# A change to a kernel

A Trainium2 kernel in Tile for eight cores. Each change is traced through the code before it is run; then its result is given, and at the end why.

## The inputs

From the reference program:

~~~python
D_MODEL = 1024
BATCH = 1
SEQ = 2048
DEPTH = 1
CHUNK = 64
Q_BLOCK = 128
EPS = 1e-6
MASK_VALUE = -1e30
MIN_FORGET = 1e-6
D_MIX = D_MODEL
S5_WIDTH = D_MIX // 4
DIFF_WIDTH = 3 * D_MIX // 8
HGRN_WIDTH = D_MIX - S5_WIDTH - DIFF_WIDTH
S5_GROUP = 16
S5_GROUPS = S5_WIDTH // S5_GROUP
S5_STATE = 64
S5_DT_MIN = 1e-3
S5_DT_MAX = 1e-1
DIFF_HEADS = 6
DIFF_VDIM = DIFF_WIDTH // DIFF_HEADS
DIFF_QKDIM = DIFF_VDIM // 2
HGRN_HEADS = 6
HGRN_DIM = HGRN_WIDTH // HGRN_HEADS
D_FF = 2816
CONV_WIDTH = 3
IN_SIZES = (S5_WIDTH,
            DIFF_WIDTH, DIFF_WIDTH, DIFF_WIDTH,
            HGRN_WIDTH, HGRN_WIDTH, HGRN_WIDTH, HGRN_WIDTH)
D_IN = sum(IN_SIZES)
kernel_name = "hybrid_s5_diffattn_hgrn2_convffn"
_first_inputs = setup_float32
_narrow_inputs = setup_float32
~~~

The reference program's inputs, by name, type and shape, before any split over the cores:

~~~text
x: bfloat16 [1, 2048, 1024]
norm_mix_g: bfloat16 [1, 1024]
w_in: bfloat16 [1, 1024, 2944]
s5_lambda_re: bfloat16 [1, 16, 64]
s5_lambda_im: bfloat16 [1, 16, 64]
s5_log_step: bfloat16 [1, 16]
s5_b_re: bfloat16 [1, 16, 64, 16]
s5_b_im: bfloat16 [1, 16, 64, 16]
s5_c_re: bfloat16 [1, 16, 16, 64]
s5_c_im: bfloat16 [1, 16, 16, 64]
s5_d: bfloat16 [1, 256]
s5_w_glu: bfloat16 [1, 256, 256]
diff_lambda_q1: bfloat16 [1, 32]
diff_lambda_k1: bfloat16 [1, 32]
diff_lambda_q2: bfloat16 [1, 32]
diff_lambda_k2: bfloat16 [1, 32]
diff_subln_g: bfloat16 [1, 64]
hgrn_lb_logits: bfloat16 [1, 384]
hgrn_norm_g: bfloat16 [1, 64]
w_out: bfloat16 [1, 1024, 1024]
norm_ffn_g: bfloat16 [1, 1024]
w_up: bfloat16 [1, 1024, 2816]
w_gate: bfloat16 [1, 1024, 2816]
conv_w: bfloat16 [1, 3, 2816]
conv_b: bfloat16 [1, 2816]
w_down: bfloat16 [1, 2816, 1024]
final_norm_g: bfloat16 [1024]
~~~

## The kernel

This version passes the check below. Parts that the changes do not touch are left out, as marked.

~~~python
import math
import ml_dtypes
import numpy as np
from concourse import mybir
import concourse.bass as bass
BF = mybir.dt.bfloat16
F32 = mybir.dt.float32
I32 = mybir.dt.int32
U16 = mybir.dt.uint16
ACT = mybir.ActivationFunctionType
ALU = mybir.AluOpType
AX = mybir.AxisListType
NC = 8
D = 1024
EPS = 1e-6
H = 6
C_U, C_Q, C_K, C_V = 0, 256, 640, 1024
C_HQ, C_HF, C_HI, C_HG = 1408, 1792, 2176, 2560
KW = H * 256
VW = H * 65
VX = 2 * VW + H
NT = 22
SLOPES = [2.0 ** (-8.0 * (i + 1) / H) for i in range(H)]
LEVELS = [64, 32, 16, 8]
def bf16(v):
    import struct
    u = struct.unpack("<I", struct.pack("<f", v))[0]
    u = (u + 0x7FFF + ((u >> 16) & 1)) & 0xFFFF0000
    return struct.unpack("<f", struct.pack("<I", u))[0]
M29 = 2.0 ** 29
TBW = 2060 - 768 + 64
ZO = TBW
KMC = 2 * VW
def core_tables():
# ... lines 35 to 39 left out
    for c in range(NC):
# ... lines 41 to 43 left out
        R = np.maximum(j[None, :] - i[:, None], 0).astype(np.float64)
# ... lines 45 to 96 left out
def input_shard_spec():
    ax = ("core_a", "core_b", "hbm")
    return {
        "s5_lambda_re": (None, ax, None),
        "s5_lambda_im": (None, ax, None),
        "s5_log_step": (None, ax),
        "s5_b_re": (None, ax, None, None),
        "s5_b_im": (None, ax, None, None),
        "s5_c_re": (None, ax, None, None),
        "s5_c_im": (None, ax, None, None),
    }
def kernel(tc, ins, outs):
    nc = tc.nc
    V, A, G, T, S = nc.vector, nc.scalar, nc.gpsimd, nc.tensor, nc.sync
# ... lines 111 to 117 left out
    with es:
# ... lines 119 to 124 left out
        def p1(name, shape, dt=F32):
            return ps1.tile(shape, dt, name=name, tag="p1")
        def p2(name, shape, dt=F32):
            return ps2.tile(shape, dt, name=name, tag="p2")
        def p3(name, shape, dt=F32):
            return ps3.tile(shape, dt, name=name, tag="p3")
        pa = p1
# ... lines 132 to 138 left out
        KN = 69
        A.preload_act_table_set("natural_log_exp_and_others")
        xc = mid.tile([128, 2, D], BF, name="xc")
# ... lines 142 to 150 left out
        hgt = pin.enter_context(tc.sbuf_pool(name="hgt", bufs=1, side="right"))
        xs = wip.tile([128, 2, D], BF, name="xs", tag="xs")
        tbf = cst.tile([128, TBW], BF, name="tbf")
        tf32 = cst.tile([128, 16], F32, name="tf32")
        rows1 = cst.tile([8, 128], BF, name="rows1")
        rows1d = cst.tile([2, 128], BF, name="rows1d")
        rows2 = cst.tile([96, 128], BF, name="rows2")
        def wtile(src, pool=None, after=None):
            t = (pool or wst).tile([128, 8, 256], BF, name="w", tag="w")
            if after is not None:
                G.tensor_copy(t[:, 0, 0:2], after)
            S.dma_start(out=t[:], in_=src)
            return t
        wi = {}
        def load_wi(j):
            n = min(256, 2944 - 256 * j)
            t = wst.tile([128, 8, 256], BF, name="w", tag="w")
            S.dma_start(out=t[:, :, 0:n], in_=w_in[0, :, 256 * j:256 * j + n].rearrange("(k p) f -> p k f", p=128))
            wi[j] = t
# ... lines 170 to 172 left out
        A.dma_start(out=rows1[0:8, :], in_=ins["norm_mix_g"][0, :].rearrange("(a b) -> a b", b=128))
# ... lines 174 to 176 left out
        A.dma_start(out=xs[:], in_=xv[bass.ds(pid, 1), :, :].rearrange("o (g p) d -> p (o g) d", p=128))
        for j in (1, 7, 8, 6, 10, 11, 9, 0):
            load_wi(j)
        sK = wip.tile([128, KW], BF, name="sK")
        sV = wip.tile([128, VX], BF, name="sV")
        kK = kvp.tile([128, NC, KW], BF, name="kK")
        kV = kvp.tile([128, NC, VX], BF, name="kV")
# ... lines 184 to 189 left out
        ident = tbf[:, 0:128]
# ... lines 191 to 197 left out
        Mk = cst.tile([128, H, 128], BF, name="Mk")
# ... lines 199 to 201 left out
        kvv = wip.tile([128, KN], F32, name="kvv")
        G.iota(kvv[:, 0:5], [[1, 5]], base=0, channel_multiplier=0, allow_small_or_imprecise_dtypes=True)
        G.iota(kvv[:, 5:69], [[4, 64]], base=4, channel_multiplier=0, allow_small_or_imprecise_dtypes=True)
        ABx = wip.tile([128, 2, 4, 32], BF, name="ABx")
        CAx = wip.tile([128, 2, 8, 32], BF, name="CAx")
        G.memset(ABx[:], 0.0)
        G.memset(CAx[:], 0.0)
        s5p = wip.tile([128, 3], BF, name="s5p")
# ... lines 210 to 213 left out
        braw = wip.tile([128, 2, 16], BF, name="braw")
        craw = wip.tile([32, 2, 64], BF, name="craw")
# ... lines 216 to 218 left out
        lamv = cst.tile([128, 4, 32], BF, name="lamv")
        sublng = cst.tile([128, 64], BF, name="sublng")
        hnorm = cst.tile([128, 64], BF, name="hnorm")
        wglu = cst.tile([128, 2, 256], BF, name="wglu")
        pc1 = cst.tile([128, 10], F32, name="pc1")
        pc2 = cst.tile([128, 96], F32, name="pc2")
# ... lines 225 to 229 left out
        mhalf = cst.tile([128, 16], F32, name="mhalf")
        V.memset(mhalf[:], -0.5)
        def rms_scale(dst, ss, n, width):
            V.tensor_scalar(ss, ss, 1.0 / width, EPS, op0=ALU.mult, op1=ALU.add)
            G.tensor_tensor(dst, ss, mhalf[:, 0:n], op=ALU.pow)
        epsc = cst.tile([128, 1], F32, name="epsc")
        V.memset(epsc[:], EPS)
        def rms_act(dst, ss, width):
            A.activation(ss, ss, ACT.Ln, scale=1.0 / width, bias=epsc[:])
            A.activation(dst, ss, ACT.Exp, scale=-0.5)
        def norm_transpose(xt, gcol, dst, pool):
            ss = sm.tile([128, 2], F32, name="ss")
            rr = sm.tile([128, 2], F32, name="rr")
# ... lines 243 to 246 left out
            xnt = pool.tile([128, 2, D], BF, name="xnt", tag="xnt", bufs=1)
# ... lines 248 to 253 left out
        hT = wip.tile([128, 8, 256], BF, name="hT")
        hsT = wip.tile([128, 8, 256], BF, name="hsT", tag="hsT")
        norm_transpose(xc, gmix, lambda g: hT[:, :, g * 128:(g + 1) * 128], wip)
        def proj_fm(col, src, n=256):
            j, o = col // 256, col % 256
            p = p1("pf", [128, 256])
            for k in range(8):
                T.matmul(p[:], lhsT=wi[j][:, k, o:o + 128], rhs=src[:, k, :], start=(k == 0), stop=(k == 7))
            return p
        def proj_tm(col, g, src, n=384):
            p = p1("ptm", [128, n])
            c0 = col
            while c0 < col + n:
                j, o = c0 // 256, c0 % 256
                m = min(256 - o, col + n - c0)
                for k in range(8):
                    T.matmul(p[:, c0 - col:c0 - col + m], lhsT=src[:, k, g * 128:(g + 1) * 128], rhs=wi[j][:, k, o:o + m],
                             start=(k == 0), stop=(k == 7))
                c0 += m
            return p
# ... lines 274 to 276 left out
        Qa = kvp.tile([128, H, 256], BF, name="Qa")
# ... lines 278 to 290 left out
        sq = hgt.tile([128, KW], BF, name="sqk", tag="dl", bufs=2)
        A.activation(sq[:], sK[:], ACT.Square)
        kn = sm.tile([128, H], F32, name="kn")
        pk1 = p2("pk1", [128, 1024])
        pk2 = p2("pk2", [128, 512])
        for n in range(3):
            T.matmul(pk1[:, n * 512:(n + 1) * 512] if n < 2 else pk2[:], lhsT=E1, rhs=sq[:, n * 512:(n + 1) * 512], start=True, stop=True)
        V.tensor_reduce(kn[:, 0:4], pk1[:].rearrange("p (h t) -> p h t", t=256), axis=AX.X, op=ALU.max)
        V.tensor_reduce(kn[:, 4:6], pk2[:].rearrange("p (h t) -> p h t", t=256), axis=AX.X, op=ALU.max)
# ... lines 300 to 313 left out
        G.dma_start(out=hnorm[:], in_=ins["hgrn_norm_g"][0, :].partition_broadcast(128))
        norm_transpose(xs, gmix, lambda g: hsT[:, :, g * 128:(g + 1) * 128], wip)
        scale = 32.0 ** -0.5
        for i in range(3):
            p = proj_fm(C_Q + 128 * i, hsT)
            for r in range(4):
                h, c = (4 * i + r) // 2, r % 2
                if r < 2:
                    V.tensor_scalar(Qa[64 * c:64 * c + 32, h, :], p[32 * r:32 * r + 32, :], scale, None, op0=ALU.mult)
                else:
                    A.mul(Qa[64 * c:64 * c + 32, h, :], p[32 * r:32 * r + 32, :], scale)
        s5f = wip.tile([128, 3], F32, name="s5f")
        V.tensor_copy(s5f[:], s5p[:])
        lre, lim = s5f[:, 0:1], s5f[:, 1:2]
        SBW, SFW = 640, 131
        s5s = hgp.tile([128, SBW], BF, name="s5s")
        s5t = hgp.tile([128, SFW], F32, name="s5t")
        s5sa = hgp.tile([128, NC, SBW], BF, name="s5sa")
        s5ta = hgp.tile([128, NC, SFW], F32, name="s5ta")
        def w1(name, shape, dt=F32):
            return wip.tile(shape, dt, name=name)
        def tt(o, a, b, op):
            V.tensor_tensor(o, a, b, op=op)
# ... lines 337 to 342 left out
        def wrap(t, n, nm):
            ti_ = w1("wi" + nm, [128, n], I32)
            tf_ = w1("wf" + nm, [128, n])
            V.tensor_copy(ti_[:], t)
            V.tensor_copy(tf_[:], ti_[:])
            tt(t, t, tf_[:], ALU.subtract)
            V.tensor_scalar(tf_[:], t, 0.5, None, op0=ALU.is_gt)
            tt(t, t, tf_[:], ALU.subtract)
            V.tensor_scalar(tf_[:], t, -0.5, None, op0=ALU.is_lt)
            tt(t, t, tf_[:], ALU.add)
# ... lines 353 to 366 left out
        sq = hgt.tile([128, KW], BF, name="sqq", tag="dl", bufs=2)
        qn = wip.tile([128, KW], BF, name="qn", tag="xnt")
        A.activation(sq[:], Qa[:].rearrange("p h t -> p (h t)"), ACT.Square)
        tiny = cst.tile([128, 1], F32, name="tiny")
        V.memset(tiny[:], 1e-30)
        pk1 = p2("pk1", [128, 1024])
        pk2 = p2("pk2", [128, 512])
        for n in range(3):
            T.matmul(pk1[:, n * 512:(n + 1) * 512] if n < 2 else pk2[:], lhsT=Eq, rhs=sq[:, n * 512:(n + 1) * 512], start=True, stop=True)
        for n in range(3):
            qnf = hgt.tile([128, 512], F32, name="qnf", tag="dl", bufs=2)
            A.activation(qnf[:], pk1[:, n * 512:(n + 1) * 512] if n < 2 else pk2[:], ACT.Ln, bias=tiny[:])
            A.activation(qn[:, n * 512:(n + 1) * 512], qnf[:], ACT.Exp, scale=0.5)
        pw = w1("pw", [128, 2, 6])
# ... lines 381 to 399 left out
        def cmul(ore, oim, are, aim, bre, bim, t):
            V.tensor_tensor(ore, are, bre, op=ALU.mult)
            V.tensor_tensor(t, aim, bim, op=ALU.mult)
            V.tensor_tensor(ore, ore, t, op=ALU.subtract)
            V.tensor_tensor(oim, are, bim, op=ALU.mult)
            V.tensor_tensor(t, aim, bre, op=ALU.mult)
            V.tensor_tensor(oim, oim, t, op=ALU.add)
# ... lines 407 to 409 left out
        Cc = w1("Cc", [128, 2, 16])
        p = p2("ct", [64, 2, 32], BF)
        for i in range(2):
            T.transpose(p[:, i], craw[:, i], ident[0:32, 0:32])
        V.tensor_copy(Cc[0:64], p[:, :, 0:16])
        V.tensor_copy(Cc[64:128], p[:, :, 16:32])
        AB = w1("AB", [128, 2, 4, 16])
        CA = w1("CA", [128, 2, 5, 16])
# ... lines 418 to 422 left out
        for e in range(2):
            pp = slice(64 * e, 64 * e + 64)
            cc_ = slice(16 * e, 16 * e + 16)
            V.tensor_copy(ABx[pp, :, :, cc_], AB[pp])
            V.tensor_copy(CAx[pp, 0, 3:8, cc_], CA[pp, 0])
            V.tensor_scalar(CAx[pp, 1, 3:8, cc_], CA[pp, 1], -1.0, None, op0=ALU.mult)
        V.tensor_copy(s5s[:, 384:640].rearrange("p (i r c) -> p i r c", i=2, r=4), CAx[:, :, 4:8, :])
        p = p2("wbt", [128, 2, 128], BF)
        for i in range(2):
            T.transpose(p[:, i], ABx[:, i].rearrange("p k c -> p (k c)"), ident)
        V.tensor_copy(s5s[:, 0:256], p[:].rearrange("p i n -> p (i n)"))
        p = p2("tpt", [128, 128])
        for k in range(4):
            for i in range(2):
# ... lines 437 to 444 left out
        def maxpass(h, Rm, Qbd, Z):
            mx = sm.tile([128, 4], F32, name="mx")
            Cht = wip.tile([128, 1024], F32, name="Ch", tag="xs")
            Ch = Cht[:, 0:512]
            G.tensor_scalar(Ch, Rm[:, 0:512], -2.0 * SLOPES[h], None, op0=ALU.mult)
            mp = sm.tile([128, 4, 2], F32, name="mp")
            for u in (3, 2, 1, 0):
                for b0 in range(0, u + 1, 2):
                    nbk = min(2, u + 1 - b0)
                    p = p2("sm", [128, 1024])
                    for bi in range(nbk):
                        r = b0 + bi
                        T.matmul(p[:, bi * 512:(bi + 1) * 512].rearrange("p (r t) -> p r t", r=2), lhsT=Qbd[:, h % 3, u],
                                 rhs=kK[:, 2 * r:2 * r + 2, h * 256:(h + 1) * 256], start=True, stop=True)
                    npl = nbk - 1 if b0 + nbk == u + 1 else nbk
                    if npl > 0:
                        V.tensor_reduce(mp[:, u, 0:1] if b0 == 0 else mp[:, u, 1:2], p[:, 0:512 * npl], axis=AX.X, op=ALU.max)
                    if u == 3 and b0 == 2:
                        V.tensor_tensor(mp[:, u, 0:1], mp[:, u, 0:1], mp[:, u, 1:2], op=ALU.max)
                    if npl < nbk:
                        V.tensor_tensor_reduce(p[:, 512 * npl:512 * nbk], p[:, 512 * npl:512 * nbk], Ch, 1.0,
                                               -3e38 if u == 0 else mp[:, u, 0:1], op0=ALU.add, op1=ALU.max,
                                               accum_out=mx[:, u:u + 1])
            V.tensor_scalar(mx[:], mx[:], -1.0, None, op0=ALU.mult)
            V.tensor_copy(Z[:, h, :, 4], mx[:])
            V.tensor_tensor(Z[:, h, :, 5], mx[:], Z[:, h, :, 4], op=ALU.subtract)
            p = p2("ra", [128, 2, 512])
            for c in range(2):
                for u in range(4):
                    T.matmul(p[64 * c + 32:64 * c + 64, c, u * 64:(u + 1) * 64], lhsT=Z[64 * c:64 * c + 64, h, u],
                             rhs=ident[64 * c:64 * c + 64, 64 * c:64 * c + 64], start=True, stop=True)
            for c in range(2):
                b = 64 * c + 32
                V.tensor_copy(Qa[b:b + 32, h, :], p[b:b + 32, c, 0:256])
        kmx = sm.tile([128, H], F32, name="kmx")
        V.tensor_reduce(kmx[:], kV[:, :, KMC:KMC + H].rearrange("p r h -> p h r"), axis=AX.X, op=ALU.max)
        V.tensor_scalar(kmx[:], kmx[:], 0.25, None, op0=ALU.mult)
        half = cst.tile([128, H], F32, name="half")
        V.memset(half[:], 0.5)
        G.tensor_tensor(kmx[:], kmx[:], half[:], op=ALU.pow)
        pk = wip.tile([128, H, 256], BF, name="pk", tag="hsT")
# ... lines 486 to 488 left out
        uq = wip.tile([128, H, 256], BF, name="uq", tag="xs")
# ... lines 490 to 492 left out
        Qaf = Qa[:].rearrange("p h t -> p (h t)")
        pk1 = p2("pk1", [128, 1024])
        pk2 = p2("pk2", [128, 512])
        gp = sm.tile([128, 4], F32, name="gp")
        for n in range(3):
            o_ = pk1[:, n * 512:(n + 1) * 512] if n < 2 else pk2[:]
            T.matmul(o_, lhsT=Es, rhs=pkf[:, n * 512:(n + 1) * 512], start=True, stop=False)
            T.matmul(o_, lhsT=Ia, rhs=Qaf[:, n * 512:(n + 1) * 512], start=False, stop=True)
        for o_, a, b in ((pk1[:], 0, 1024), (pk2[:], 1024, 1536)):
            for c in range(2):
                q32 = slice(64 * c + 32, 64 * c + 64)
                V.scalar_tensor_tensor(Qaf[q32, a:b], uqf[q32, a:b], -1.0, o_[q32, :], op0=ALU.mult, op1=ALU.add)
            V.tensor_tensor_reduce(o_, uqf[:, a:b], o_, 1.0, 0.0, op0=ALU.add, op1=ALU.max,
                                   accum_out=gp[:, a // 1024:a // 1024 + 1])
        V.tensor_tensor(gp[:, 2:3], gp[:, 0:1], gp[:, 1:2], op=ALU.max)
        fl = sm.tile([128, 1], BF, name="fl")
        V.tensor_scalar(fl[:], gp[:, 2:3], 66.0, None, op0=ALU.is_gt)
        onec = cst.tile([128, 1], BF, name="onec")
        V.memset(onec[:], 1.0)
        pfl = p2("pfl", [1, 1])
        T.matmul(pfl[:], lhsT=fl[:], rhs=onec[:], start=True, stop=True)
        fli = sm.tile([1, 1], I32, name="fli")
        V.tensor_copy(fli[:], pfl[:])
        def kblk(c, h, j):
            return kK[64 * c:64 * c + 64, j // 2, h * 256 + (j % 2) * 128:h * 256 + (j % 2) * 128 + 128]
        def vblk(h, j):
            o = (j % 2) * VW + h * 65
            return kV[:, j // 2, o:o + 65]
        PDs = [atp.tile([128, 2, 2, 8, 128], BF, name="PD%d" % i, bufs=1) for i in range(2)]
        for t in PDs:
# ... lines 523 to 525 left out
        with tc.If(unsafe > 0):
            if True:
                Rm = wip.tile([128, 1024], F32, name="Rm", tag="hsT")
                S.dma_start(out=Rm[:, 0:512], in_=rmd[bass.ds(pid, 1), :, :].rearrange("o p f -> p (o f)"))
                Zt = atp.tile([128, 768], BF, name="Zt", tag="PF")[:]
                S.dma_start(out=Zt, in_=bfd[:, ZO:ZO + 768])
                Z = Zt.rearrange("p (h u m) -> p h u m", h=H, u=4)
                Qb = [(atp, wip)[i].tile([128, 3, 4, 128], BF, name="Qb%d" % i, tag=("PF", "xnt")[i]) for i in range(2)]
# ... lines 534 to 543 left out
        ff = hgt.tile([128, 3, 256], F32, name="ff", tag="dl", bufs=2)
        kk = wip.tile([128, 3, 256], BF, name="kk", tag="sV")
        qq = wip.tile([128, 3, 256], BF, name="qq", tag="sK")
        vv = hgp.tile([128, 2, 384], BF, name="vv")
        sg = hgp.tile([128, 2, 384], BF, name="sg")
# ... lines 549 to 553 left out
        lf = hgt.tile([128, 3, 256], F32, name="lf", tag="dl", bufs=2)
        A.activation(lf[:], ff[:], ACT.Ln, bias=1.0)
        fo = hgt.tile([128, 768], BF, name="fo", tag="el", bufs=2)
        A.activation(fo[:], lf[:].rearrange("p i t -> p (i t)"), ACT.Exp, scale=-1.0)
        G.tensor_tensor(kk[:].rearrange("p i t -> p (i t)"), ff[:].rearrange("p i t -> p (i t)"), fo[:], op=ALU.mult)
        bb = hgt.tile([128, 3, 256], F32, name="bb")
        ones = cst.tile([128, 1], F32, name="ones")
# ... lines 561 to 569 left out
        for src in (qq, sg):
            sf_ = src[:].rearrange("p a b -> p (a b)")
            e1 = hgt.tile([128, 768], BF, name="e1", tag="el", bufs=2)
            e2 = hgt.tile([128, 768], F32, name="e2", tag="dl", bufs=2)
            e3 = hgt.tile([128, 768], BF, name="e3", tag="el", bufs=2)
# ... lines 575 to 580 left out
        for g in range(2):
            p = proj_tm(C_HI, g, hT)
            V.tensor_copy(vv[:, g], p[:])
        uT = hgp.tile([128, 2, 256], BF, name="uT")
        for i in range(2):
            p = proj_fm(C_U + 128 * i, hT)
            V.tensor_copy(uT[:, i], p[:])
        STW = 3 * 64 + 3 + 16
        st = hgp.tile([128, STW], F32, name="st")
        sta = hgp.tile([128, NC, STW], F32, name="sta")
# ... lines 591 to 594 left out
        m20 = cst.tile([128, 1], F32, name="m20")
        V.memset(m20[:], -29.0 * math.log(2.0))
        SM = hgp.tile([128, 2, 3, 2, 128], BF, name="SM")
        SB = hgp.tile([128, 2, 3, 128], BF, name="SB")
        def scores(lh, rh, li):
            for e in range(2):
                hp = slice(64 * e, 64 * e + 64)
                for i0, ni in ((0, 2), (2, 1)):
                    p = p1("hs", [128, 4, 128])
                    for i in range(i0, i0 + ni):
                        for g in range(2):
                            ts_ = slice(g * 128, (g + 1) * 128)
                            T.matmul(p[:, (i - i0) * 2 + g], lhsT=lh[hp, i, ts_], rhs=rh[hp, i, ts_], start=True, stop=True)
                    o_ = SM[:, e, i0:i0 + ni].rearrange("p i g t -> p (i g) t")
                    m_ = hm[:, li].unsqueeze(1).to_broadcast([128, 2 * ni, 128])
                    if li == 4:
                        V.tensor_tensor(o_, p[:, 0:2 * ni], m_, op=ALU.mult)
                    elif li <= 1:
                        hf = LEVELS[li]
                        for q0 in range(0, 128, 2 * hf):
                            A.copy(o_[q0:q0 + hf, :, q0 + hf:q0 + 2 * hf], p[q0:q0 + hf, 0:2 * ni, q0 + hf:q0 + 2 * hf])
                    else:
                        V.copy_predicated(o_, m_.bitcast(U16), p[:, 0:2 * ni])
        dl = hgt.tile([128, 768], F32, name="dl", tag="dl", bufs=2)
        bv = bbf.rearrange("p (n b) -> p n b", b=8)
        G.tensor_tensor(dl[:].rearrange("p (n b) -> p n b", b=8), bv, bv[:, :, 3:4].to_broadcast([128, 96, 8]), op=ALU.subtract)
        XD = hgt.tile([128, 3, 256], BF, name="XD", tag="X", bufs=2)
        XQ = hgt.tile([128, 3, 256], BF, name="XQ", tag="X", bufs=2)
        el = hgt.tile([128, 768], BF, name="el", tag="el", bufs=2)
        A.activation(el[:], dl[:], ACT.Exp, bias=m20[:])
        V.tensor_tensor(XQ[:].rearrange("p i t -> p (i t)"), el[:], qqf, op=ALU.mult)
        el = hgt.tile([128, 768], BF, name="el", tag="el", bufs=2)
        A.activation(el[:], dl[:], ACT.Exp, scale=-1.0)
        V.tensor_tensor(XD[:].rearrange("p i t -> p (i t)"), el[:], kkf, op=ALU.mult)
        scores(XD, XQ, 4)
        qe = hgp.tile([128, 3, 256], BF, name="qe")
        el = hgt.tile([128, 768], BF, name="el", tag="el", bufs=2)
        A.activation(el[:], bbf, ACT.Exp)
        V.tensor_tensor(qe[:].rearrange("p i t -> p (i t)"), el[:], qqf, op=ALU.mult)
        ke = hgt.tile([128, 3, 256], BF, name="ke", tag="X", bufs=2)
        el = hgt.tile([128, 768], BF, name="el", tag="el", bufs=2)
# ... lines 636 to 638 left out
        keT = hgt.tile([128, 2, 384], BF, name="keT", tag="el", bufs=2)
        for g in range(2):
            p = p1("ket", [128, 384], BF)
            for i in range(3):
                T.transpose(p[:, i * 128:(i + 1) * 128], ke[:, i, g * 128:(g + 1) * 128], ident)
            V.tensor_copy(keT[:, g], p[:])
        for i in range(3):
            p = p1("send", [128, 128])
            for g in range(2):
                T.matmul(p[:], lhsT=keT[:, g, i * 128:(i + 1) * 128], rhs=vv[:, g, i * 128:(i + 1) * 128],
                         start=(g == 0), stop=(g == 1))
            for e in range(2):
                V.tensor_copy(st[64 * e:64 * e + 64, i * 64:(i + 1) * 64], p[64 * e:64 * e + 64, 64 * e:64 * e + 64])
        U = hgp.tile([128, 8, 64], BF, name="U")
# ... lines 653 to 657 left out
        for i in range(2):
            for q in range(8):
                T.matmul(Xp[i][:, q], lhsT=s5sa[:, q, i * 128:(i + 1) * 128], rhs=U[:, q], start=True, stop=True)
        cph, sph = s5ta[:, :, 0:64], s5ta[:, :, 64:128]
        zin = hgp.tile([128, 2, 8, 64], F32, name="zin")
        zt = wip.tile([128, 2, 8, 64], F32, name="zt", tag="xs")
# ... lines 664 to 669 left out
        r4 = hgp.tile([128, 8, 64], F32, name="r4")
        V.tensor_copy(r4[:], s5ta[:, :, 128:129].to_broadcast([128, 8, 64]))
        V.memset(r4[:, :, 0:1], 0.0)
        zz = wip.tile([128, 2, 8, 64], F32, name="zz", tag="hsT")
# ... lines 674 to 677 left out
        te = hgt.tile([128, 8], F32, name="te")
# ... lines 679 to 683 left out
        for li, hf in enumerate([128] + LEVELS):
            B = 2 * hf
            nb = 768 // B
            dl = hgt.tile([128, 768], F32, name="dl", tag="dl", bufs=2)
            el = hgt.tile([128, 768], BF, name="el", tag="el", bufs=2)
            X = hgt.tile([128, 3, 256], BF, name="X", tag="X", bufs=2)
            bv = bbf.rearrange("p (n b) -> p n b", b=B)
            dv = dl[:].rearrange("p (n b) -> p n b", b=B)
            ev = el[:].rearrange("p (n b) -> p n b", b=B)
            xv_ = X[:].rearrange("p i t -> p (i t)").rearrange("p (n b) -> p n b", b=B)
            ref = bv[:, :, hf - 1:hf].to_broadcast([128, nb, hf])
            G.tensor_tensor(dv[:, :, 0:hf], ref, bv[:, :, 0:hf], op=ALU.subtract)
            G.tensor_tensor(dv[:, :, hf:B], bv[:, :, hf:B], ref, op=ALU.subtract)
            A.activation(el[:], dl[:], ACT.Exp)
            V.tensor_tensor(xv_[:, :, 0:hf], ev[:, :, 0:hf], kkf.rearrange("p (n b) -> p n b", b=B)[:, :, 0:hf], op=ALU.mult)
            V.tensor_tensor(xv_[:, :, hf:B], ev[:, :, hf:B], qqf.rearrange("p (n b) -> p n b", b=B)[:, :, hf:B], op=ALU.mult)
            if li == 0:
                for e in range(2):
                    hp = slice(64 * e, 64 * e + 64)
                    p = p1("h128", [128, 3, 128])
                    for i in range(3):
                        T.matmul(p[:, i], lhsT=X[hp, i, 0:128], rhs=X[hp, i, 128:256], start=True, stop=True)
                    A.copy(SB[:, e], p[:])
            else:
                scores(X, X, li - 1)
        pt = p1("pt2", [128, 98], BF)
        T.transpose(pt[:, 0:96], rows2[:], ident[0:96, 0:96])
        V.tensor_copy(pc2[:], pt[:, 0:96])
        pt = p1("pt3", [128, 2, 4], BF)
        T.transpose(pt[:, 0, 0:2], rows1d[:], ident[0:2, 0:2])
        V.tensor_copy(pc1[:, 8:10], pt[:, 0, 0:2])
        wof = []
        for k2 in range(4):
            t = wst.tile([128, 2, D], BF, name="w", tag="w")
            S.dma_start(out=t[:], in_=ins["w_out"][0, 256 * k2:256 * k2 + 256, :].rearrange("(k p) f -> p k f", p=128))
            wof.append(t)
        S.dma_start(out=wglu[:], in_=ins["s5_w_glu"][0].rearrange("(k p) f -> p k f", p=128))
        def wff_src(i):
            nm = ("w_up", "w_gate")[i % 2]
            return ins[nm][0, :, (i // 2) * 256:(i // 2 + 1) * 256].rearrange("(k p) f -> p k f", p=128)
        wfs = [wtile(wff_src(i)) for i in range(5)]
        sub8 = cst.tile([128, 64], F32, name="sub8")
        V.tensor_scalar(sub8[:], sublng[:], 0.8, None, op0=ALU.mult)
        mixT = atp.tile([128, 8, 256], BF, name="mixT", bufs=1)
        lam = cst.tile([128, 8], F32, name="lam")
        lp = cst.tile([128, 2, 32], F32, name="lp")
# ... lines 730 to 735 left out
        def hgrn_carry():
            dm = hgp.tile([128, 8, 3], F32, name="dm")
            G.tensor_tensor(dm[:], sta[:, :, 192:195], mless.unsqueeze(2).to_broadcast([128, 8, 3]), op=ALU.mult)
            G.tensor_tensor(dm[:], dm[:], mnot.unsqueeze(2).to_broadcast([128, 8, 3]), op=ALU.add)
            sf = sta[:, 0, 0:192]
            sin = sf.rearrange("p (i v) -> p i v", i=3)
            V.tensor_scalar(sf, sf, mless[:, 0:1], None, op0=ALU.mult)
            for r in range(1, NC - 1):
                V.tensor_tensor(sin, sin, dm[:, r].unsqueeze(2).to_broadcast([128, 3, 64]), op=ALU.mult)
                V.scalar_tensor_tensor(sf, sta[:, r, 0:192], mless[:, r:r + 1], sf, op0=ALU.mult, op1=ALU.add)
            sbd = hgt.tile([128, 3, 128], BF, name="sbd", tag="el", bufs=2)
            G.memset(sbd[:], 0.0)
            for e in range(2):
                G.tensor_copy(sbd[64 * e:64 * e + 64, :, 64 * e:64 * e + 64], sin[64 * e:64 * e + 64])
            return sbd
        def hgrn_out(sbd):
            Yc = hgt.tile([128, 2, 384], F32, name="Yc", tag="dl", bufs=2)
            for i in range(3):
                for g in range(2):
                    p = pa("ho", [128, 128])
                    T.matmul(p[:], lhsT=qe[:, i, g * 128:(g + 1) * 128], rhs=sbd[:, i], start=True, stop=False)
                    for e in range(2):
                        vs = slice(i * 128 + e * 64, i * 128 + e * 64 + 64)
                        if g == 1:
                            T.matmul(p[:, e * 64:e * 64 + 64], lhsT=SB[:, e, i], rhs=vv[:, 0, vs], start=False, stop=False)
                        T.matmul(p[:, e * 64:e * 64 + 64], lhsT=SM[:, e, i, g], rhs=vv[:, g, vs], start=False, stop=(e == 1))
                    A.copy(Yc[:, g, i * 128:(i + 1) * 128], p[:])
            sqc = hgt.tile([128, 2, 384], F32, name="sqc", tag="dl", bufs=2)
            ssx = sm.tile([128, 12], F32, name="ssx")
            rrx = sm.tile([128, 12], F32, name="rrx")
            A.activation(sqc[:], Yc[:], ACT.Square)
            V.tensor_reduce(ssx[:], sqc[:].rearrange("p g (h e) -> p (g h) e", e=64), axis=AX.X, op=ALU.add)
            rms_act(rrx[:], ssx[:], 64)
            V.tensor_tensor(Yc[:].rearrange("p g (h e) -> p (g h) e", e=64), Yc[:].rearrange("p g (h e) -> p (g h) e", e=64),
                            rrx[:].unsqueeze(2).to_broadcast([128, 12, 64]), op=ALU.mult)
            ycb = hgt.tile([128, 2, 384], BF, name="ycb", tag="X", bufs=2)
            V.tensor_tensor(ycb[:], Yc[:], sg[:], op=ALU.mult)
            return ycb
        def hgrn_fin(ycb):
            for g in range(2):
                p = p1("yct", [128, 3, 128], BF)
                for i in range(3):
                    T.transpose(p[:, i], ycb[:, g, i * 128:(i + 1) * 128], ident)
                A.copy(mixT[:, 5:8, g * 128:(g + 1) * 128], p[:])
        def s5_carry():
            M = wip.tile([128, 8, 2, 2, 8], F32, name="M", tag="CAx")
            stm = wip.tile([128, 8, 16], F32, name="stm", tag="ABx")
            G.tensor_tensor(stm[:], sta[:, :, 195:211], mless.unsqueeze(2).to_broadcast([128, 8, 16]), op=ALU.mult)
            xin = sm.tile([128, 2, 8], F32, name="xin")
            xn2 = sm.tile([128, 2, 2, 8], F32, name="xn2")
            xt8 = sm.tile([128, 8], F32, name="xt8")
            mlr = mless.unsqueeze(2).to_broadcast([128, 8, 8])
            are, aim = (s5ta[:, :, 129 + i].unsqueeze(1).to_broadcast([128, 8, 8]) for i in range(2))
            G.tensor_tensor(M[:, :, 0, 0], are, mlr, op=ALU.mult)
            G.tensor_tensor(M[:, :, 0, 0], M[:, :, 0, 0], mnot.unsqueeze(2).to_broadcast([128, 8, 8]), op=ALU.add)
            G.tensor_copy(M[:, :, 1, 1], M[:, :, 0, 0])
            G.tensor_tensor(M[:, :, 0, 1], aim, mlr, op=ALU.mult)
            G.tensor_scalar(M[:, :, 1, 0], M[:, :, 0, 1], -1.0, None, op0=ALU.mult)
            G.tensor_copy(xin[:], stm[:, 0].rearrange("p (i q) -> p i q", i=2))
            for r in range(1, NC - 1):
                G.tensor_tensor(xn2[:], M[:, r], xin[:].unsqueeze(2).to_broadcast([128, 2, 2, 8]), op=ALU.mult)
                G.tensor_tensor(xin[:], xn2[:, 0], xn2[:, 1], op=ALU.add)
                G.tensor_tensor(xin[:], xin[:], stm[:, r].rearrange("p (i q) -> p i q", i=2), op=ALU.add)
            zz = wip.tile([128, 2, 8, 64], F32, name="zz2", tag="hsT")
            zt = wip.tile([128, 2, 8, 64], F32, name="zt2", tag="xs")
            XP = wip.tile([128, 2, 8, 64], BF, name="XP", tag="hT")
            for i in range(2):
                G.tensor_tensor(xt8[:], s5ta[:, :, 128], xin[:, i], op=ALU.mult)
                G.tensor_tensor(zin[:, i, :, 0], zin[:, i, :, 0], xt8[:], op=ALU.add)
                G.tensor_copy(XP[:, i, :, 0], xin[:, i])
                V.tensor_tensor_scan(zz[:, i].rearrange("p q j -> p (q j)"), r4[:].rearrange("p q j -> p (q j)"),
                                     zin[:, i].rearrange("p q j -> p (q j)"), 0.0, op0=ALU.mult, op1=ALU.add)
            G.tensor_tensor(zt[:, 1], zz[:, 0], sph, op=ALU.mult)
            V.tensor_tensor(zin[:, 0], zz[:, 0], cph, op=ALU.mult)
            V.tensor_tensor(zt[:, 0], zz[:, 1], sph, op=ALU.mult)
            V.tensor_tensor(XP[:, 0, :, 1:64], zin[:, 0, :, 0:63], zt[:, 0, :, 0:63], op=ALU.subtract)
            V.tensor_tensor(zin[:, 1], zz[:, 1], cph, op=ALU.mult)
            V.tensor_tensor(XP[:, 1, :, 1:64], zin[:, 1, :, 0:63], zt[:, 1, :, 0:63], op=ALU.add)
            return XP, zt
        def sigm(o, a, sc=1.0):
            A.activation(o, a, ACT.Exp, scale=-sc)
            A.activation(o, o, ACT.Ln, bias=1.0)
            A.activation(o, o, ACT.Exp, scale=-1.0)
        def s5_out(XP, zt):
            py = pa("py", [128, 2, 256])
            pyv = py[:].rearrange("p f (j r) -> p f r j", r=4)
            for q in range(8):
                a, f = q % 4, q // 4
                for r in range(4):
                    o = pyv[32 * a:32 * a + 32, f, r]
                    tpz = (0, 32 * a)
                    T.matmul(o, lhsT=s5sa[:, q, 256 + r * 32:288 + r * 32], rhs=U[:, q], start=True, stop=False, tile_position=tpz)
                    T.matmul(o, lhsT=s5sa[:, q, 384 + r * 32:416 + r * 32], rhs=XP[:, 0, q], start=False, stop=False, tile_position=tpz)
                    T.matmul(o, lhsT=s5sa[:, q, 512 + r * 32:544 + r * 32], rhs=XP[:, 1, q], start=False, stop=True, tile_position=tpz)
            ysf = zt[:].rearrange("p i q j -> p (i q j)")[:, 0:512].rearrange("p (f t) -> p f t", f=2)
            zg = wip.tile([128, 2, 256], BF, name="zg", tag="xnt")
            for f in range(2):
                V.scalar_tensor_tensor(ysf[:, f], uT[:, f], pc1[:, 8 + f:9 + f], py[:, f], op0=ALU.mult, op1=ALU.add)
            y2 = wip.tile([128, 2, 256], F32, name="y2", tag="hsT")
            A.activation(y2[:], ysf, ACT.Square)
            V.scalar_tensor_tensor(y2[:], y2[:], 1.59576912161 / 0.0713548162726, ysf, op0=ALU.add, op1=ALU.mult)
            V.tensor_scalar(y2[:], y2[:], -40.0 / 0.0713548162726, 40.0 / 0.0713548162726, op0=ALU.max, op1=ALU.min)
            sigm(y2[:], y2[:], 0.0713548162726)
            V.tensor_tensor(zg[:], y2[:], ysf, op=ALU.mult)
            return zg
        def s5_fin(zg):
            for m in range(2):
                p = p1("glu", [128, 256])
                for k in range(2):
                    T.matmul(p[:], lhsT=wglu[:, k, m * 128:(m + 1) * 128], rhs=zg[:, k], start=(k == 0), stop=(k == 1))
                t = sm.tile([128, 256], F32, name="tg")
                V.tensor_scalar(t[:], p[:], -40.0, None, op0=ALU.max)
                sigm(t[:], t[:])
                V.tensor_tensor(mixT[:, m], t[:], zg[:, m], op=ALU.mult)
        pend = []
        def pop():
            if pend:
                pend.pop(0)()
        Yats = {}
        def pv(h, PF, PD, po, c):
            for g in range(2):
                for j in range(8 * g + 8):
                    if j < 8 * g:
                        w = PF[:, c, j]
                    else:
                        w = PD[:, c, g, j - 8 * g]
                    T.matmul(po[:, g * 2 + c, 0:65], lhsT=w, rhs=vblk(h, j),
                             start=(c == 0 and g == 0 and j == 0), stop=(c == 1 and g == 1 and j == 15))
        def head_out(h, po):
            e_ = h % 2
            if e_ == 0:
                Yats[h // 2] = atp.tile([128, 2, 128], F32, name="Yat")
            Yat = Yats[h // 2]
            rs = sm.tile([128, 4], F32, name="rs")
            t1 = sm.tile([128, 2, 64], F32, name="t1")
            pov = po[:].rearrange("p (g c) e -> p g c e", c=2)
            V.reciprocal(rs[:], po[:, :, 64])
            V.tensor_scalar(rs[:, 1:4:2], rs[:, 1:4:2], lam[:, 4:5], None, op0=ALU.mult)
            ya = Yat[:, :, e_ * 64:(e_ + 1) * 64]
            V.tensor_tensor(ya, pov[:, :, 0, 0:64], rs[:, 0:3:2].unsqueeze(2).to_broadcast([128, 2, 64]), op=ALU.mult)
            V.tensor_tensor(t1[:], pov[:, :, 1, 0:64], rs[:, 1:4:2].unsqueeze(2).to_broadcast([128, 2, 64]), op=ALU.mult)
            V.tensor_tensor(ya, ya, t1[:], op=ALU.subtract)
            if e_ == 1:
                kt = h // 2
                sq = atp.tile([128, 2, 128], F32, name="sqa", bufs=1)
                ssx = sm.tile([128, 4], F32, name="ssa")
                rrx = sm.tile([128, 4], F32, name="rra")
                V.tensor_tensor(sq[:], Yat[:], Yat[:], op=ALU.mult)
                V.tensor_reduce(ssx[:], sq[:].rearrange("p g (h e) -> p (g h) e", e=64), axis=AX.X, op=ALU.add)
                rms_act(rrx[:], ssx[:], 64)
                yb = atp.tile([128, 2, 128], BF, name="yb")
                for g in range(2):
                    for e in range(2):
                        V.scalar_tensor_tensor(yb[:, g, e * 64:e * 64 + 64], Yat[:, g, e * 64:e * 64 + 64],
                                               rrx[:, 2 * g + e:2 * g + e + 1], sub8[:], op0=ALU.mult, op1=ALU.mult)
                return yb
        yRs = {}
        def pair_send(kt, yb):
            p = p3("ybt", [128, 2, 128], BF)
            for g in range(2):
                T.transpose(p[:, g], yb[:, g], ident)
            yS = atp.tile([128, 8, 32], BF, name="yS")
            yR = atp.tile([128, 8, 32], BF, name="yR")
            V.tensor_copy(yS[:].rearrange("p s a -> p (s a)"), p[:].rearrange("p g t -> p (g t)"))
            with tc.collective(replica_groups=groups, shared_outs=[yR[:]], sems=1) as cc:
                (r_,) = cc.sems
                cc.remote_dma_broadcast_einops(yR[:], yS[:], remote_sem=r_, rearrange="R P S F -> S P R F")
                cc.wait_inc(r_, 16, acquire=[yR[:]])
            yRs[kt] = yR
        def pair_recv(kt):
            V.tensor_copy(mixT[:, 2 + kt].rearrange("p (a r) -> p r a", r=8), yRs[kt][:])
        def finish_head(h, po):
            yb = head_out(h, po)
            if yb is not None and h < H - 1:
                pend.extend([lambda: None] * 2)
                pend.append(lambda: pair_send(h // 2, yb))
                pend.extend([lambda: None] * 3)
                pend.append(lambda: pair_recv(h // 2))
            elif yb is not None:
                pair_send(h // 2, yb)
                pair_recv(h // 2)
        msx = ExitStack()
        msx.enter_context(tc.manual_schedule(engines={mybir.EngineType.PE}))
        for h in range(H):
            if h == 0:
                xp_ = s5_carry()
                sbd_ = hgrn_carry()
            PF = atp.tile([128, 2, 8, 128], BF, name="PF")
            PD = PDs[h % 2]
            def tri(dst, a, first=True, last=True):
                for d in range(2):
                    for u in range(2):
                        for c in range(2):
                            cp = slice(64 * c, 64 * c + 64)
                            T.matmul(dst[c][:, 2 * d + u], lhsT=kblk(c, h, 8 * d + 2 * a + u),
                                     rhs=Qa[cp, h, 128 * d + 32 * a:128 * d + 128],
                                     start=(first and d == 0 and u == 0), stop=False)
                for d in range(2):
                    for c in range(2):
                        cp = slice(64 * c, 64 * c + 64)
                        T.matmul(dst[c][:, 2 * d:2 * d + 2, 0:32], lhsT=Mk[cp, h], rhs=pat[cp], start=False, stop=(last and d == 1))
            pf = [p2("st", [128, 8, 128]) for c in range(2)]
            for j in range(8):
                for c in range(2):
                    T.matmul(pf[c][:, j], lhsT=kblk(c, h, j), rhs=Qa[64 * c:64 * c + 64, h, 128:256],
                             start=(j % 4 == 0), stop=(j % 4 == 3))
            for c in range(2):
                A.activation(PF[:, c], pf[c][:], ACT.Exp)
            pop()
            p = p2("st", [128, 2, 4, 128])
            tri([p[:, c] for c in range(2)], 0)
            A.activation(PD[:, :, :, 0:2].rearrange("p c d j q -> p (c d) (j q)"),
                         p[:].rearrange("p c (d u) q -> p (c d) (u q)", u=2), ACT.Exp)
            pop()
            p = p2("st", [128, 2, 512])
            tri([p[:, c, 0:384].rearrange("p (b q) -> p b q", q=96) for c in range(2)], 1)
            for c in range(2):
                A.activation(PD[:, c, :, 2:4, 32:128], p[:, c, 0:384].rearrange("p (d u q) -> p d u q", d=2, u=2), ACT.Exp)
            pop()
            p = p2("st", [128, 2, 512])
            pzs = [[p[:, c, o:o + 4 * w].rearrange("p (b q) -> p b q", b=4) for c in range(2)] for w, o in ((64, 0), (32, 256))]
            for a_ in (2, 3):
                tri(pzs[a_ - 2], a_, first=(a_ == 2), last=(a_ == 3))
            for a_ in (2, 3):
                for c in range(2):
                    A.activation(PD[:, c, :, 2 * a_:2 * a_ + 2, 32 * a_:128],
                                 pzs[a_ - 2][c].rearrange("p (d u) q -> p d u q", d=2), ACT.Exp)
            pop()
            po = p3("po", [128, 4, 66])
            pend.insert(0, lambda h=h, PF=PF, PD=PD, po=po: pv(h, PF, PD, po, 0))
            pend.insert(1, lambda h=h, PF=PF, PD=PD, po=po: (pv(h, PF, PD, po, 1), finish_head(h, po)))
            if h == 3:
                zg_ = s5_out(*xp_)
            if h == 4:
                ycb_ = hgrn_out(sbd_)
            if h == H - 1:
                s5_fin(zg_)
                hgrn_fin(ycb_)
                pin.close()
                hgs.close()
                xmp = es.enter_context(tc.sbuf_pool(name="xmp", bufs=1))
                gfin = xmp.tile([128, D], BF, name="gfin")
                G.dma_start(out=gfin[:], in_=ins["final_norm_g"][:].partition_broadcast(128))
                wsx = ExitStack()
                wsb = wsx.enter_context(tc.sbuf_pool(name="wsb", bufs=12, reuse_waits="tile"))
                with tc.high_priority():
                    while pend:
                        pop()
        wfs += [wtile(wff_src(i), wsb, after=yRs[2][:, 0, 0:2]) for i in range(5, 9)]
        xm = xmp.tile([128, 2, D], F32, name="xm")
        ops = [p2("op", [128, D]) for g in range(2)]
        for ks in ((-1, 0, 1, 5, 6, 7, 2, 3), (4,)):
            for g in range(2):
                for n in range(2):
                    for k in ks:
                        ns = slice(n * 512, (n + 1) * 512)
                        if k < 0:
                            T.matmul(ops[g][:, ns], lhsT=ident, rhs=xc[:, g, ns], start=True, stop=False)
                        else:
                            T.matmul(ops[g][:, ns], lhsT=mixT[:, k, g * 128:(g + 1) * 128],
                                     rhs=wof[k // 2][:, k % 2, ns], start=False, stop=(k == 4))
        msx.close()
        atx.close()
        ph1.close()
        fin = es.enter_context(tc.sbuf_pool(name="fin", bufs=1, side="right", reuse_waits="tile"))
        h2 = xmp.tile([128, 8, 258], BF, name="h2")
        ss = sm.tile([128, 2], F32, name="ss")
        rr = sm.tile([128, 2], F32, name="rr")
        xnt = xmp.tile([128, 2, D], BF, name="xnt")
        for g in range(2):
            A.activation(xnt[:, g], ops[g][:], ACT.Square, accum_out=ss[:, g:g + 1])
            rms_act(rr[:, g:g + 1], ss[:, g:g + 1], D)
        for g in range(2):
            if g == 0:
                V.tensor_scalar(xnt[:, g], ops[g][:], rr[:, g:g + 1], None, op0=ALU.mult)
            else:
                A.activation(xnt[:, g], ops[g][:], ACT.Copy, scale=rr[:, g:g + 1])
            tp = p1("tp", [128, 8, 128], BF)
            for k in range(8):
                T.transpose(tp[:, k], xnt[:, g, k * 128:(k + 1) * 128], ident)
            V.tensor_tensor(h2[:, :, 2 + g * 128:2 + (g + 1) * 128], tp[:], gffn.unsqueeze(2).to_broadcast([128, 8, 128]), op=ALU.mult)
        for g in range(2):
            A.copy(xm[:, g], ops[g][:])
        hs_ = fin.tile([128, 16], BF, name="hs_")
        halo = fin.tile([128, 9, 16], BF, name="halo")
# ... lines 1021 to 1027 left out
        act = fin.tile([128, NT, 256], BF, name="act")
# ... lines 1029 to 1031 left out
        for q in range(11):
            t = fin.tile([128, 2, D], BF, name="wd", tag="wd", bufs=11)
            G.tensor_copy(t[:, 0, 0:2], halo[:, 1, 0:2])
            S.dma_start(out=t[:], in_=ins["w_down"][0, q * 256:(q + 1) * 256, :].rearrange("(k p) f -> p k f", p=128))
            wds.append(t)
        cb = pc2[:, 8:30]
        cw = [pc2[:, 30 + 22 * w:52 + 22 * w] for w in range(3)]
        for t in range(NT):
            wup, wgt = wfs[2 * (t // 2)], wfs[2 * (t // 2) + 1]
            cs = slice((t % 2) * 128, (t % 2) * 128 + 128)
            if t % 2 == 0:
                pug = p2("pug", [128, 2, 512])
                pu = pug[:, 0, 0:258]
                pg = pug[:, 1, 0:256]
            else:
                pu = p1("pu", [128, 258])[:]
                pg = p3("pg", [128, 256])[:]
# ... lines 1049 to 1052 left out
            u2 = fin.tile([128, 256], F32, name="u2", bufs=3)
# ... lines 1054 to 1056 left out
            ge = fin.tile([128, 256], BF, name="ge", bufs=3)
# ... lines 1058 to 1061 left out
        oall = oap.tile([128, 2, NC, D], BF, name="oall")
        for g in range(2):
            p = p2("dn", [128, D])
            for n in range(2):
                for t in range(NT):
# ... lines 1067 to 1069 left out
            ss = sm.tile([128, 1], F32, name="ssf")
            rr = sm.tile([128, 1], F32, name="rrf")
            scr = p2("scr", [128, D])
            A.activation(scr[:], xm[:, g], ACT.Square, accum_out=ss[:])
            rms_scale(rr[:], ss[:], 1, D)
            of = fin.tile([128, D], BF, name="of", bufs=2)
# ... lines 1076 to 1082 left out
~~~

## The check

Each version is built for the chip and then run in the instruction-level simulator with its race detector on. The run must end, and the outputs must be finite and agree with the reference within bounds. A version can fail by a data race, a semaphore race, a deadlock, NaN or inf, wrong values, a read of memory that it has not written, or a refusal by the build. The simulator fills memory that was never written with NaN and refuses most reads of bytes that still belong to an earlier tile. Tile gives a tile its slot at its first write; tiles of one tag take their slots in the order in which the code first writes them, while other ready work may be reordered; a deadlock over slots is found when the kernel is built.

## Change 1, to the kernel above

~~~diff
--- before.py
+++ after.py
@@ -748,18 +748,23 @@
             for e in range(2):
                 G.tensor_copy(sbd[64 * e:64 * e + 64, :, 64 * e:64 * e + 64], sin[64 * e:64 * e + 64])
             return sbd
-        def hgrn_out(sbd):
-            Yc = hgt.tile([128, 2, 384], F32, name="Yc", tag="dl", bufs=2)
-            for i in range(3):
-                for g in range(2):
-                    p = pa("ho", [128, 128])
-                    T.matmul(p[:], lhsT=qe[:, i, g * 128:(g + 1) * 128], rhs=sbd[:, i], start=True, stop=False)
-                    for e in range(2):
-                        vs = slice(i * 128 + e * 64, i * 128 + e * 64 + 64)
-                        if g == 1:
-                            T.matmul(p[:, e * 64:e * 64 + 64], lhsT=SB[:, e, i], rhs=vv[:, 0, vs], start=False, stop=False)
-                        T.matmul(p[:, e * 64:e * 64 + 64], lhsT=SM[:, e, i, g], rhs=vv[:, g, vs], start=False, stop=(e == 1))
-                    A.copy(Yc[:, g, i * 128:(i + 1) * 128], p[:])
+        hs5 = {}
+        def ho_part(i):
+            sbd = hs5["sbd"]
+            if i == 0:
+                hs5["Yc"] = hgt.tile([128, 2, 384], F32, name="Yc", tag="dl", bufs=2)
+            Yc = hs5["Yc"]
+            for g in range(2):
+                p = pa("ho", [128, 128])
+                T.matmul(p[:], lhsT=qe[:, i, g * 128:(g + 1) * 128], rhs=sbd[:, i], start=True, stop=False)
+                for e in range(2):
+                    vs = slice(i * 128 + e * 64, i * 128 + e * 64 + 64)
+                    if g == 1:
+                        T.matmul(p[:, e * 64:e * 64 + 64], lhsT=SB[:, e, i], rhs=vv[:, 0, vs], start=False, stop=False)
+                    T.matmul(p[:, e * 64:e * 64 + 64], lhsT=SM[:, e, i, g], rhs=vv[:, g, vs], start=False, stop=(e == 1))
+                A.copy(Yc[:, g, i * 128:(i + 1) * 128], p[:])
+        def hgrn_norm():
+            Yc = hs5["Yc"]
             sqc = hgt.tile([128, 2, 384], F32, name="sqc", tag="dl", bufs=2)
             ssx = sm.tile([128, 12], F32, name="ssx")
             rrx = sm.tile([128, 12], F32, name="rrx")
@@ -770,8 +775,9 @@
                             rrx[:].unsqueeze(2).to_broadcast([128, 12, 64]), op=ALU.mult)
             ycb = hgt.tile([128, 2, 384], BF, name="ycb", tag="X", bufs=2)
             V.tensor_tensor(ycb[:], Yc[:], sg[:], op=ALU.mult)
-            return ycb
-        def hgrn_fin(ycb):
+            hs5["ycb"] = ycb
+        def hgrn_fin():
+            ycb = hs5["ycb"]
             for g in range(2):
                 p = p1("yct", [128, 3, 128], BF)
                 for i in range(3):
@@ -847,10 +853,29 @@
                 V.tensor_scalar(t[:], p[:], -40.0, None, op0=ALU.max)
                 sigm(t[:], t[:])
                 V.tensor_tensor(mixT[:, m], t[:], zg[:, m], op=ALU.mult)
+        ops = []
+        def op_part(g, ks):
+            if len(ops) <= g:
+                ops.append(p2("op", [128, D]))
+            for n in range(2):
+                for k in ks:
+                    ns = slice(n * 512, (n + 1) * 512)
+                    if k < 0:
+                        T.matmul(ops[g][:, ns], lhsT=ident, rhs=xc[:, g, ns], start=True, stop=False)
+                    else:
+                        T.matmul(ops[g][:, ns], lhsT=mixT[:, k, g * 128:(g + 1) * 128],
+                                 rhs=wof[k // 2][:, k % 2, ns], start=False, stop=(k == 4))
         pend = []
+        SIDE = 4
+        def s5_o():
+            hs5["zg"] = s5_out(*xp_)
+        side = [s5_o, lambda: ho_part(0), lambda: ho_part(1), lambda: ho_part(2), hgrn_norm,
+                lambda: None, lambda: s5_fin(hs5["zg"]), lambda: hgrn_fin()]
         def pop():
             if pend:
                 pend.pop(0)()
+            if h >= SIDE and side:
+                side.pop(0)()
         Yats = {}
         def pv(h, PF, PD, po, c):
             for g in range(2):
@@ -907,19 +932,21 @@
         def finish_head(h, po):
             yb = head_out(h, po)
             if yb is not None and h < H - 1:
-                pend.extend([lambda: None] * 2)
+                pend.extend([lambda: None] * 4)
                 pend.append(lambda: pair_send(h // 2, yb))
                 pend.extend([lambda: None] * 3)
                 pend.append(lambda: pair_recv(h // 2))
             elif yb is not None:
+                op_part(0, (-1, 0, 1, 5, 6, 7, 2, 3))
                 pair_send(h // 2, yb)
+                op_part(1, (-1, 0, 1, 5, 6, 7, 2, 3))
                 pair_recv(h // 2)
         msx = ExitStack()
         msx.enter_context(tc.manual_schedule(engines={mybir.EngineType.PE}))
         for h in range(H):
             if h == 0:
                 xp_ = s5_carry()
-                sbd_ = hgrn_carry()
+                hs5["sbd"] = hgrn_carry()
             PF = atp.tile([128, 2, 8, 128], BF, name="PF")
             PD = PDs[h % 2]
             def tri(dst, a, first=True, last=True):
@@ -964,13 +991,9 @@
             po = p3("po", [128, 4, 66])
             pend.insert(0, lambda h=h, PF=PF, PD=PD, po=po: pv(h, PF, PD, po, 0))
             pend.insert(1, lambda h=h, PF=PF, PD=PD, po=po: (pv(h, PF, PD, po, 1), finish_head(h, po)))
-            if h == 3:
-                zg_ = s5_out(*xp_)
-            if h == 4:
-                ycb_ = hgrn_out(sbd_)
             if h == H - 1:
-                s5_fin(zg_)
-                hgrn_fin(ycb_)
+                while side:
+                    side.pop(0)()
                 pin.close()
                 hgs.close()
                 xmp = es.enter_context(tc.sbuf_pool(name="xmp", bufs=1))
@@ -983,17 +1006,8 @@
                         pop()
         wfs += [wtile(wff_src(i), wsb, after=yRs[2][:, 0, 0:2]) for i in range(5, 9)]
         xm = xmp.tile([128, 2, D], F32, name="xm")
-        ops = [p2("op", [128, D]) for g in range(2)]
-        for ks in ((-1, 0, 1, 5, 6, 7, 2, 3), (4,)):
-            for g in range(2):
-                for n in range(2):
-                    for k in ks:
-                        ns = slice(n * 512, (n + 1) * 512)
-                        if k < 0:
-                            T.matmul(ops[g][:, ns], lhsT=ident, rhs=xc[:, g, ns], start=True, stop=False)
-                        else:
-                            T.matmul(ops[g][:, ns], lhsT=mixT[:, k, g * 128:(g + 1) * 128],
-                                     rhs=wof[k // 2][:, k % 2, ns], start=False, stop=(k == 4))
+        for g in range(2):
+            op_part(g, (4,))
         msx.close()
         atx.close()
         ph1.close()
~~~

### Trace

1. Hunks in order.
 - `hgrn_out` splits into `ho_part(i)` and `hgrn_norm()`, passing data through dict `hs5`. It touches tags "dl" and "X" of `hgt`, and PSUM tag "p1" ("ho").
 - `hgrn_fin` takes `ycb` from `hs5` (PSUM "yct", `mixT[:, 5:8]`).
 - A new `op_part(g, ks)` allocates `ops[g]` from PSUM tag "p2" on its first call and issues the output projection from `xc`, `mixT` and `wof`.
 - A new `side` list is popped by `pop()` when `h >= SIDE`, with SIDE = 4.
 - `finish_head` has 4 empty entries where it had 2. For the last head it calls `op_part(0, ...)` and `op_part(1, ...)` around `pair_send`.
 - In the loop, `hs5["sbd"]` replaces `sbd_`. The h == 3 and h == 4 calls go, and `side` is drained at h == 5.
 - The final projection shrinks to `op_part(g, (4,))` for each g.

2. Names. `pop()` reads `h` from the kernel's loop, and every call of `pop()` lies inside that loop, so `h` is bound. `xp_` and `hs5["sbd"]` are set at h = 0, before h = 4. `hs5["Yc"]` is set by `ho_part(0)` before parts 1 and 2, `hs5["ycb"]` by `hgrn_norm` before `hgrn_fin`, and `hs5["zg"]` by `s5_o` before `s5_fin`. `ops` is filled at index 0, then 1, before `op_part(g, (4,))` and the later `ops[g]` reads. Inside `finish_head`, `h` is the parameter, so the appended lambdas keep h // 2 for their own head. Every name resolves.

3. The side list by trips. Each trip of h makes four `pop()` calls. At h = 4 they take `s5_o`, `ho_part(0)`, `ho_part(1)` and `ho_part(2)`. At h = 5 they take `hgrn_norm`, the empty entry, `s5_fin` and `hgrn_fin`. All eight are gone by the fourth pop of h = 5, so `while side` finds nothing, and it would come before `pin.close()` and `hgs.close()` anyway. `mixT[:, 0:2]` and `mixT[:, 5:8]` are therefore written in program order before the drain of `pend`.

4. Do the side pieces block on slots? `Yc` and `sqc` are the two "dl" tiles, live together from `hgrn_norm` on, with bufs=2. `sbd` is in "el" and `ycb` in "X", as before. The "ho" tile is evacuated by `A.copy` at once, and "py" is read by the two `scalar_tensor_tensor` calls. Neither uses "p2", which the `st` tiles use. No later p1 tile in the loop waits on something issued only afterwards. Nothing circular appears.

5. The `pend` queue with four empty entries, by hand. N is empty, S and R are send and recv of a pair.
 - h = 0: nothing to pop. Then pv0(0), pv1(0) are inserted at the front.
 - h = 1: pops pv0(0), pv1(0). Head 0 is even, so `head_out` returns None. Inserts head 1.
 - h = 2: pops pv0(1), pv1(1). `finish_head(1)` appends N N N N S0 N N N R0. Two N are popped, leaving N N S0 N N N R0. Inserts head 2.
 - h = 3: pops pv0(2), pv1(2), N, N. Left: S0 N N N R0. Inserts head 3.
 - h = 4: pops pv0(3), pv1(3). The latter appends N N N N S1 N N N R1. Pops S0 and N. Left: N N R0 N N N N S1 N N N R1. Inserts head 4.
 - h = 5: pops pv0(4), pv1(4), N, N. Left: R0 N N N N S1 N N N R1. Inserts pv0(5), pv1(5) at the front.
 - Drain: pv0(5), then pv1(5) with `finish_head(5)`, and only afterwards R0, S1 and R1.

6. What does `finish_head(5)` read at that moment? After `head_out(5, po)` it runs `op_part(0, (-1, 0, 1, 5, 6, 7, 2, 3))`. For k = 2 the operand is `mixT[:, 2, 0:128]`, for k = 3 it is `mixT[:, 3, 0:128]`. The only writer of those columns is `V.tensor_copy(mixT[:, 2 + kt]..., yRs[kt][:])` in `pair_recv(kt)`: kt = 0 for column 2, kt = 1 for column 3. By step 5, R0 and R1 both still sit in `pend`. S1 has not even been issued, so pair 1's broadcast has not started.

7. Could something else have filled them? Of the writers of `mixT`, `s5_fin` covers columns 0 and 1, `hgrn_fin` 5 to 7, and `pair_recv` 2 to 4. No memset of `mixT` is printed. The tile is allocated `bufs=1` once, after the left-out lines have finished with the projection weights, and lines 730 to 735 sit between it and `hgrn_carry`. They are unseen, but by position they follow `lp` and `lam`, so nothing printed suggests a fill. Even a fill would leave wrong values, since pairs 0 and 1 would be missing from the sums.

8. Could scheduling rescue the order? Tile records a dependency from the access history at trace time. A read traced before a write becomes a write-after-read edge: `pair_recv(0)` must wait for the matmul. The projection cannot be pushed behind it, and PE is under `manual_schedule` as well. Every schedule reads columns 2 and 3 first.

9. Was the old order sound with two empty entries? There R0 was popped at h = 5, while S1 and R1 ran in the drain. The projection stood after the whole drain, so all columns 0 to 7 had been written. The old place of the code, not the count of entries, gave the protection; moving it into `finish_head` drops it. R1 would be late even with two entries.

10. Does a deadlock come first? `ops[0]` and `ops[1]` take "p2" slots after the last `st` tile, whose Exp reads do not depend on the projection. `pair_send` uses p3 ("ybt"), so S1 still gets its slot after `po` of head 5 is read by `head_out`. The tile `yb` of pair 1 stays live past that of pair 2, as in the old drain order. Pair 0's is now live when pair 1's is written; two slots cover that, because S0 releases pair 0's long before pair 2. `yR` runs in the order pair 0, 2, 1. Pair 0's is freed by R0, ahead of S1, so two slots suffice. No cycle shows.

11. Accumulation. `start=True` falls only on k = -1 per 512-column bank, and the later k = 4 matmul continues with `start=False`. Each `ops[g]` keeps its two banks while other groups use other tiles, so the `first_mm` clearing over a whole bank, as the Trainium skill's PSUM page states it, does not touch it.

12. Weighing. Certain on every schedule is the read in step 6: PE streams `mixT[:, 2]` and `mixT[:, 3]` before `pair_recv(0)` and `pair_recv(1)` write them. The bytes are either unwritten (NaN fill) or an earlier tile's, both caught at the read. NaN in the sums would be its consequence, met later. The forecast is a failure by a read of memory that was never written.

Verdict before the run: it reads memory that it has not written, or goes out of bounds (chance of passing: 4 in 100).

### Result

The version read memory that it had not written, or went out of bounds.

~~~text
concourse.bass_interp.WorkerFailure: Worker process crashed during simulation: 1 (exit code 1), 2 (exit code 1), 3 (exit code 1), 4 (exit code 1), 5 (exit code 1), 6 (exit code 1), 7 (exit code 1), 8 (exit code 1)
Worker 1 raised RuntimeError: Attempt to read data for sbuf tensor mixT_1390 (id: 175) accessed memory that's uninitialized
(The other workers' errors are in this exception's `raised`, and on stderr.)
~~~

## Trying a fix

Steps 5 and 6 found it: the refused `mixT_1390` is `mixT`, read by the new `op_part` calls for k = 2 and 3 ahead of R0 and R1. One entry less between send and recv puts R0 at h = 5; k = 3 must follow the drain.

~~~diff
--- before.py
+++ after.py
@@ -935,10 +935,10 @@
                 pend.extend([lambda: None] * 4)
                 pend.append(lambda: pair_send(h // 2, yb))
-                pend.extend([lambda: None] * 3)
+                pend.extend([lambda: None] * 2)
                 pend.append(lambda: pair_recv(h // 2))
             elif yb is not None:
-                op_part(0, (-1, 0, 1, 5, 6, 7, 2, 3))
+                op_part(0, (-1, 0, 1, 5, 6, 7, 2))
                 pair_send(h // 2, yb)
-                op_part(1, (-1, 0, 1, 5, 6, 7, 2, 3))
+                op_part(1, (-1, 0, 1, 5, 6, 7, 2))
                 pair_recv(h // 2)
         msx = ExitStack()
@@ -1008,5 +1008,5 @@
         xm = xmp.tile([128, 2, D], F32, name="xm")
         for g in range(2):
-            op_part(g, (4,))
+            op_part(g, (3, 4))
         msx.close()
         atx.close()
~~~

The pops of h = 5 become pv0(4), pv1(4), N, R0, so column 2 is written before `finish_head(5)`. Column 3 is read after the drain has run R1. Each bank still gets k = -1 first, every k once, and k = 4 last. R0 again precedes pair 2's broadcast, as before the change. The remaining risk is a hidden slot or semaphore fault in the moved side pieces; none shows in the printed lines. Chance of passing: 86 in 100.

The patched version passed the check.

The run confirms the patched order in the simulator; it was not run on a chip. The patch cures the fault: R0 is the fourth pop of h = 5, and column 3 is read after R1. It gives up the early product of column 3 and one entry between send and recv; the four entries before the send stay. The run tested the edits together, so none is proven alone.

## Why change 1 failed

The rule is program order: a read traced before its slice's writer does not wait for that writer. The early read comes from the calls of `op_part` in `finish_head` for the last head: `pend.insert(0, ...)` and `pend.insert(1, ...)` put that head in front of every send and recv still queued. Before the change the projection stood after `while pend: pop()`.

A chip would be harmed: no printed line fills those columns earlier, so the projection would multiply stale SBUF bytes (not run).

The trace in hindsight. The forecast was right. Steps 5 and 6 decided it: the queue run by hand, then the writer of columns 2 and 3 sought.

Step 9 holds when recounted with two empty entries: `finish_head(1)` appends N N S0 N N N R0, and h = 2 then pops N and N. After pv0(2) and pv1(2), h = 3 pops S0 and N; after pv0(3) and pv1(3), h = 4 pops N and N. So R0 is the third pop of h = 5, and S1 and R1 are left for the drain. The patched version leaves S1 and R1 there too, which is why column 3 had to move behind it.

Step 7 left a fill in unprinted lines open; the message settles that some bytes read had none.

To carry over. When a consumer moves into a callback of a deferred queue that also takes front insertions, run the queue by hand to the drain and check that every producer of each operand slice, queued there or issued elsewhere, comes earlier in program order.
